# A change to a kernel

A Trainium2 kernel in Tile for eight cores. Each change is traced through the code before it is run; then its result is given, and at the end why.

## The inputs

From the reference program:

~~~python
D_MODEL = 1024
BATCH = 1
SEQ = 1024
DEPTH = 2
N_META = 16
BLOCK = 128
MLA_HEADS = 4
Q_LORA = 256
KV_LORA = 256
QK_NOPE = 128
QK_ROPE = 64
QK_HEAD = QK_NOPE + QK_ROPE
V_HEAD = 128
MLA_WIDTH = MLA_HEADS * V_HEAD
RET_HEADS = 4
RET_HEAD = 128
RET_WIDTH = RET_HEADS * RET_HEAD
MIX_WIDTH = MLA_WIDTH + RET_WIDTH
IN_SIZES = (Q_LORA, KV_LORA, QK_ROPE, RET_WIDTH, RET_WIDTH, RET_WIDTH, RET_WIDTH)
N_IN = sum(IN_SIZES)
D_FF = -(-(8 * D_MODEL) // (3 * 256)) * 256
ROPE_BASE = 10000.0
EPS = 1e-6
NEG_INF = -1e30
kernel_name = "hybrid_mla_retention_swiglu"
_drawn_inputs = setup_float32
def setup_float32(seed: int = 0) -> dict:
    key = jax.random.key(0)
    ks = jax.random.split(key, 20)
    def w(k, shape, fan_in):
        return jax.random.normal(k, shape, jnp.float32) * fan_in ** -0.5
    def gain(k, shape):
        return 1.0 + 0.02 * jax.random.normal(k, shape, jnp.float32)
    return {
        "x": jax.random.normal(ks[0], (BATCH, SEQ, D_MODEL), jnp.float32),
        "meta_tokens": jax.random.normal(ks[1], (N_META, D_MODEL), jnp.float32),
        "attn_norm_g": gain(ks[2], (DEPTH, D_MODEL)),
        "w_in": w(ks[3], (DEPTH, D_MODEL, N_IN), D_MODEL),
        "q_a_norm_g": gain(ks[4], (DEPTH, Q_LORA)),
        "w_q_b": w(ks[5], (DEPTH, Q_LORA, MLA_HEADS * QK_HEAD), Q_LORA),
        "kv_a_norm_g": gain(ks[6], (DEPTH, KV_LORA)),
        "w_kv_b": w(ks[7], (DEPTH, KV_LORA, MLA_HEADS * (QK_NOPE + V_HEAD)), KV_LORA),
        "q_norm_g": gain(ks[8], (DEPTH, QK_HEAD)),
        "k_norm_g": gain(ks[9], (DEPTH, QK_HEAD)),
        "mla_out_norm_g": gain(ks[10], (DEPTH, MLA_WIDTH)),
        "ret_norm_g": gain(ks[11], (DEPTH, RET_WIDTH)),
        "ret_norm_b": 0.02 * jax.random.normal(ks[12], (DEPTH, RET_WIDTH), jnp.float32),
        "w_out": w(ks[13], (DEPTH, MIX_WIDTH, D_MODEL), MIX_WIDTH),
        "ffn_norm_g": gain(ks[14], (DEPTH, D_MODEL)),
        "w_gate_up": w(ks[15], (DEPTH, D_MODEL, 2 * D_FF), D_MODEL),
        "w_down": w(ks[16], (DEPTH, D_FF, D_MODEL), D_FF),
    }
def setup_float32(seed=0):
    import zlib
    import numpy as np
    out = dict(_drawn_inputs(seed))
    spreads = {}
    factors = {'q_a_norm_g': 4.605,
     'q_norm_g': 4.995,
     'k_norm_g': 4.458,
     'mla_out_norm_g': 3.331,
     'ret_norm_g': 6.061,
     'ret_norm_b': 5.621,
     'ffn_norm_g': 3.393}
    for name, (base, spread) in spreads.items():
        noise = np.random.default_rng([zlib.crc32(name.encode()), seed]).standard_normal(out[name].shape)
        drawn = base * np.exp(spread * noise) if base else spread * noise
        out[name] = __import__('jax').numpy.asarray(drawn.astype(out[name].dtype))
    for name, factor in factors.items():
        out[name] = (out[name] * factor).astype(out[name].dtype)
    return out
def setup_inputs():
    return {k: jnp.asarray(v).astype(jnp.bfloat16) for k, v in setup_float32(0).items()}
~~~

## The kernel

This version passes the check below. Parts that the changes do not touch are left out, as marked.

~~~python
import ml_dtypes
import numpy as np
import concourse.bass as bass
import concourse.tile as tile
from concourse import mybir
F32 = mybir.dt.float32
BF = mybir.dt.bfloat16
FH = mybir.dt.float16
ACT = mybir.ActivationFunctionType
ALU = mybir.AluOpType
AX = mybir.AxisListType
ALL = ("core_a", "core_b", "hbm")
GROUPS = [list(range(8))]
T = 130
EPS = 1e-6
# ... lines 16 to 18 left out
def host_tables():
# ... lines 20 to 22 left out
    ks = 128.0 ** -0.5
    t = {}
    rope = np.zeros((8, 128, 4, T), np.float32)
# ... lines 26 to 32 left out
    for c in range(8):
# ... lines 34 to 36 left out
        rope[c, :, 0] = np.tile(np.cos(am).T, (4, 1))
        rope[c, :, 1] = np.tile(np.sin(am).T, (4, 1))
        rope[c, :, 2] = np.tile(np.cos(ar).T, (2, 1))
        rope[c, :, 3] = np.tile(np.sin(ar).T, (2, 1))
# ... lines 41 to 58 left out
    xi = np.broadcast_to(np.stack([np.exp((idx + 1) * lg[h]) for h in range(4)])[None], (128, 4, 128))
    zeta = np.stack([np.exp((127 - idx) * lg[h]) * ks for h in range(4)], 1)
# ... lines 61 to 67 left out
    def rot(D, n):
        m = np.zeros((128, 128))
        for b in range(n):
            for i in range(D // 2):
                m[b * D + i, b * D + i + D // 2] = -1.0
                m[b * D + i + D // 2, b * D + i] = 1.0
        return m
# ... lines 75 to 88 left out
def kernel(tc, ins, outs):
    nc = tc.nc
    V, S, G, P, SY = nc.vector, nc.scalar, nc.gpsimd, nc.tensor, nc.sync
    tabs = {k: nc.inline_tensor(np.ascontiguousarray(v), name="tab_" + k) for k, v in host_tables().items()}
# ... lines 93 to 95 left out
    with ExitStack() as st:
        cp = st.enter_context(tc.sbuf_pool(name="cst", bufs=1))
        wp = st.enter_context(tc.sbuf_pool(name="wts", bufs=1))
        ap_ = st.enter_context(tc.sbuf_pool(name="act", bufs=1))
        pp = st.enter_context(tc.psum_pool(name="ps", bufs=1))
        def mm(shape=(128, 512), dt=F32, n=None):
            return pp.tile(list(shape), dt, name="mm", tag="mm", bufs=4)
        def big(shape, dt=F32):
            return pp.tile(list(shape), dt, name="big", tag="big", bufs=2)
        SH = {"kh16": ("x16", 2), "rv16": ("x16", 2), "qh16": ("x16", 2), "rk_": ("rn", 1), "rqn": ("rn", 1), "sqn": ("sqn", 1),
              "sqn2": ("sqn", 1), "xt": ("b2k", 2), "mt": ("b2k", 2), "sq": ("b2k", 2), "om": ("b2k", 2), "hT": ("hg", 1), "identf": ("on", 2)}
        def act(name, shape, dt, bufs=1):
            tag, bufs = SH.get(name, (name, bufs))
# ... lines 109 to 126 stand in the diff
        V.memset(ga2[:], 0.0)
        gb = cp.tile([40, 128], BF, name="gb")
        off = {"k_norm_g": 8, "q_norm_g": 10}
        S.dma_start(out=ga2[0:4, 0:128], in_=ins["kv_a_norm_g"].rearrange("l (k p) -> (l k) p", p=128))
        SY.dma_start(out=ga2[8:10, 0:192], in_=ins["k_norm_g"][:, :])
        mats = cp.tile([128, 640], FH, name="mats")
        S.dma_start(out=mats[:], in_=tabs["mats"][:, :])
        pc = cp.tile([128, 164], F32, name="pc")
        G.dma_start(out=pc[:], in_=tabs["percore"][bass.ds(pid * 128, 128), :])
        mask = cp.tile([128, 1024], BF, name="mask")
# ... lines 137 to 143 stand in the diff
            G.dma_start(out=gb[r:r + k, :], in_=ins[n].rearrange("l (k p) -> (l k) p", p=128))
            off[n] = r
            r += k
        ident = mats[:, 0:128]
        r64T, r128T, dupT, rdupT = [mats[:, 128 * i:128 * i + 128] for i in range(1, 5)]
        o1024, o256, o1 = [ones[:, 128 * i:128 * i + 128] for i in range(3)]
        opar = [ones[:, 384 + 128 * i:512 + 128 * i] for i in range(2)]
        identb = ones[:, 640:768]
        dec = cst[:, 0:512]
# ... lines 153 to 181 stand in the diff
        V.memset(pmz2[:], 0.0)
        qmz = cp.tile([128, 3, 4, 32], FH, name="qmz")
        V.memset(qmz[:], 0.0)
        sz = cp.tile([128, 2, 128], FH, name="sz")
        V.memset(sz[:], 0.0)
        mallv = cp.tile([128, 512], FH, name="mallv")
# ... lines 188 to 193 stand in the diff
            w = {}
            win = ins["w_in"][l].rearrange("(k p) n -> p k n", p=128)
            wa = wp.tile([128, 8, 576], BF, name="wa", tag="wa", bufs=1)
            SY.dma_start(out=wa[:, :, 256:576], in_=win[:, :, 256:576])
            wkv = wp.tile([128, 2, 1024], BF, name="wkv", tag="wkv", bufs=1)
            SY.dma_start(out=wkv[:], in_=ins["w_kv_b"][l].rearrange("(k p) n -> p k n", p=128))
            SY.dma_start(out=wa[:, :, 0:256], in_=win[:, :, 0:256])
            wq = wp.tile([128, 2, 768], BF, name="wq", tag="wq", bufs=1)
            w["a"], w["kv"], w["q"] = wa, wkv, wq
            for i, nm in ((1, "rk"), (2, "rv"), (0, "rq"), (3, "rg")):
# ... lines 204 to 217 left out
        def fload(l, w):
# ... lines 219 to 231 left out
        def powm(o, i, eps):
            S.activation(o, i, ACT.Ln, bias=epsc[:, 0:1] if eps == EPS else epsc[:, 1:2])
            S.activation(o, o, ACT.Exp, scale=-0.5)
        GRP = ((0, 3), (3, 3), (6, 2))
        class Norm:
            def __init__(self, gain, TT):
# ... lines 238 to 240 left out
                self.ps = None
            def feed(self, a, n):
                TT = self.TT
                S.activation(self.sq[:, a:a + n, 0:TT], h[:, a:a + n, 0:TT], ACT.Square)
                if self.ps is None:
                    self.ps = mm([128, T])
                for k in range(a, a + n):
                    P.matmul(self.ps[:, 0:TT], o1024, self.sq[:, k, 0:TT], start=k == 0, stop=k == 7)
            def scale(self, a, n, eng):
                eng.tensor_tensor(self.hg[:, a:a + n, 0:self.TT], h[:, a:a + n, 0:self.TT],
# ... lines 251 to 256 stand in the diff
                for a in range(0, 6, 2):
                    V.tensor_tensor(hn[:, a:a + 2, 0:TT], self.hg[:, a:a + 2, 0:TT],
                                    bc(rs[:, 0:TT].unsqueeze(1), [128, 2, TT]), op=ALU.mult)
                for k in (6, 7):
                    V.scalar_tensor_tensor(hn[:, k, 0:TT], h[:, k, 0:TT], self.gain[:, k:k + 1], rs[:, 0:TT], op0=ALU.mult, op1=ALU.mult)
                return hn
        def lin(ps, w, c0, n, src, t0, t1):
# ... lines 264 to 277 stand in the diff
            hn = na.finish()
# ... lines 279 to 339 stand in the diff
                P.matmul(pvm[:], ckn[:, k, 128:130], wv[:, k, :, 128:256], start=k == 0, stop=k == 1)
            S.copy(mvsend[:], pvm[:])
            with tc.collective(replica_groups=GROUPS, shared_outs=[KT[:], VA[:], mallv[:]], sems=4, stream="kv") as cc:
                inc = []
                for j in range(2):
                    inc.append(cc.remote_dma_broadcast_einops(KT[:, j].rearrange("p r a t -> p r (a t)"),
                                                              ksend[:, j].rearrange("p a t -> p (a t)"),
                                                              remote_sem=cc.sems[j], repeat="R p f -> S p R f"))
                i3 = cc.remote_dma_broadcast_einops(mallv[0:16, :], mvsend[:], remote_sem=cc.sems[3], repeat="R p f -> S (R p) f")
                inc.append(cc.remote_dma_broadcast_einops(VA[:], vsend[:], remote_sem=cc.sems[2], repeat="R p f -> S p R f"))
                for j in range(2):
# ... lines 351 to 441 stand in the diff
                P.transpose(pv2[:, i, :], rv16[:, i, 0:128], ident)
            S.copy(rv[:], pv2[:])
            pm = mm([2, 8, 128], FH)
            for i in range(4):
# ... lines 446 to 451 stand in the diff
            usend = act("usend", [128, 512], FH)
            S.copy(usend[:], pu[:].rearrange("p a f -> p (a f)"))
            with tc.collective(replica_groups=GROUPS, shared_outs=[mall[:], UA[:]], sems=2, stream="u") as cc:
                i1 = cc.remote_dma_broadcast_einops(mall[0:16].rearrange("p a f -> p (a f)"), msend[:].rearrange("p a f -> p (a f)"),
                                                    remote_sem=cc.sems[0], repeat="R p f -> S (R p) f")
# ... lines 457 to 491 stand in the diff
            smm = act("smm", [128, 4, 16], F32)
            nb = act("nb", [128, 4], F32)
            ssum = act("ssum", [128, 8], F32)
            oss = act("oss", [128, 8], F32)
            y = act("y", [128, 8, T], FH)
            hd = {}
            def metascores():
                psm_ = mm([128, 4, 16])
                for hh in range(4):
                    P.matmul(psm_[:, hh, :], qn[:, hh, 0:128], KT[:, hh // 2, :, hh % 2, 128:130], start=True, stop=False)
                    P.matmul(psm_[:, hh, :], qrz[:, hh, 0:128], KT[:, hh // 2, :, 2, 128:130], start=False, stop=True)
                V.tensor_reduce(mx[:], psm_[:], axis=AX.X, op=ALU.max)
                S.copy(smm[:], psm_[:])
            def scores(hh):
# ... lines 506 to 514 left out
            def probs(hh):
                pr_ = act("pr_", [128, 1024], FH, bufs=2)
                S.activation(pr_[:], hd["S", hh][:], ACT.Exp, bias=nb[:, hh:hh + 1], scale=sc, accum_out=ssum[:, hh:hh + 1])
                S.activation(pmz2[:, hh % 2, 0:16], smm[:, hh, :], ACT.Exp, bias=nb[:, hh:hh + 1], scale=sc, accum_out=ssum[:, 4 + hh:5 + hh])
                s_ = ssum[:, hh:hh + 1]
                G.tensor_tensor(s_, s_, ssum[:, 4 + hh:5 + hh], op=ALU.add)
                G.tensor_scalar(oss[:, 4 + hh:5 + hh], s_, s_, EPS, op0=ALU.mult, op1=ALU.mult)
                hd["P", hh] = pr_
            def turn(hh):
# ... lines 524 to 530 left out
                V.tensor_copy(out=ptm[:], in_=hd["X"][:, hh, :])
                hd["T", hh] = (pt, ptm)
            def values(hh):
                pt, ptm = hd["T", hh]
                po = hd["O"][:, hh, :]
                P.matmul(po, ptm[:], mallv[:, 128 * hh:128 * hh + 128], start=True, stop=False)
                for i in range(8):
                    P.matmul(po, pt[:, i, :], VA[:, i, 128 * hh:128 * hh + 128], start=False, stop=i == 7)
# ... lines 539 to 546 left out
            def onorm(hh):
                hd["N", hh] = rms_rows(hd["O"][:, hh, :], oss[:, 4 + hh:5 + hh], oss[:, hh:hh + 1], "on")
            def yout(hh):
                P.transpose(hd["X"][:, 4 + hh, :], hd["N", hh][:], ident)
                S.activation(y[:, hh, 0:128], hd["X"][:, 4 + hh, :], ACT.Copy, scale=GB[:, mo + hh:mo + hh + 1])
            def stack(src, nm):
                ps = mm([128, 128])
# ... lines 554 to 571 left out
            def metastate():
                kmz = act("kmz", [128, 4, 128], FH)
                G.tensor_tensor(kmz[:], mall[:, 0, :].rearrange("p (h d) -> p h d", h=4), bc(zeta[:, 4:8].unsqueeze(2), [128, 4, 128]), op=ALU.mult)
                pu0 = mm([128, 4, 128])
                for i in range(4):
                    P.matmul(pu0[:, i, :], kmz[:, i, :], mall[:, 1, 128 * i:128 * i + 128], start=True, stop=True)
                u0 = act("u0", [128, 4, 128], FH)
                S.copy(u0[:], pu0[:])
                return u0
            def state(u0):
                pst_ = mm([128, 4, 128])
                for i in range(4):
                    P.matmul(pst_[:, i, :], diag[:, i, :], u0[:, i, :], start=True, stop=False)
                    for c in range(8):
                        P.matmul(pst_[:, i, :], diag[:, 4 * c + 4 + i, :], UA[:, c, 128 * i:128 * i + 128], start=False, stop=c == 7)
                sst = act("sst", [128, 4, 128], FH)
                S.copy(sst[:], pst_[:])
                return sst
            def cross(sst):
                por = mm([128, 4, 128])
                for i in range(4):
                    P.matmul(por[:, i, :], srt[:, i, :], rv[:, i, :], start=True, stop=False)
                    P.matmul(por[:, i, :], qx[:, i, :], sst[:, i, :], start=False, stop=True)
                return gnorm(por, 4, "orn")
            def yret(orn):
                prT = mm([128, 4, 128], FH)
                for i in range(4):
                    P.transpose(prT[:, i, :], orn[:, i, :], ident)
                tt = act("tt", [128, 4, 128], F32)
                V.tensor_tensor(tt[:], prT[:], sg[:, :, 0:128], op=ALU.mult)
                V.tensor_tensor(y[:, 4:8, 0:128], tt[:], sgb[:, :, 0:128], op=ALU.add)
            def mq_scores():
                for i, src in enumerate((qn, qrz, qh)):
                    G.tensor_copy(out=qmz[:, i, :, 0:2], in_=src[:, :, 128:130])
                qm = [qmz[:, i].rearrange("p h i -> p (h i)") for i in range(3)]
# ... lines 607 to 615 left out
                sume = act("sume", [128, 3], F32)
# ... lines 617 to 620 left out
            def mq_ret(qm):
# ... lines 622 to 630 left out
            def mq_out():
# ... lines 632 to 636 left out
                pom = mm([128, 2, 128])
# ... lines 638 to 640 left out
            def mq_norm(pom, sume):
                onm = rms_rows(pom[:, 0, :], sume[:, 1:2], sume[:, 2:3], "onm")
                orm = gnorm(pom[:, 1:2, :], 1, "orm")
                return onm, orm
            def mq_y(onm, orm):
                pmT = mm([128, 2, 128], FH)
                P.transpose(pmT[:, 0, :], onm[:], ident)
                P.transpose(pmT[:, 1, :], orm[:, 0, :], ident)
                v0 = pmT[:, 0, :].rearrange("p (h i) -> p h i", h=4)
                v1 = pmT[:, 1, :].rearrange("p (h i) -> p h i", h=4)
                V.tensor_tensor(y[:, 0:4, 128:130], v0[:, :, 0:2], bc(GB[:, mo:mo + 4].unsqueeze(2), [128, 4, 2]), op=ALU.mult)
# ... lines 652 to 719 stand in the diff
                    nf.scale(o0, n, (G, V)[g])
            hf = nf.finish()
            aa = act("aa", [128, 22, T], BF)
            for i in range(11):
                pg = mm([128, 2, T])
                pu_ = mm([128, 2, T])
                for j in range(2):
                    lin(pg[:, j, 0:TQ], w["g%d" % i], 128 * j, 128, hf, 0, TQ)
                for j in range(2):
                    lin(pu_[:, j, 0:TQ], w["g%d" % i], 256 + 128 * j, 128, hf, 0, TQ)
                th = act("th", [128, 2, T], F32, bufs=2)
# ... lines 731 to 734 left out
            if first:
                pre = S.preload_act_table_set("natural_log_exp_and_others")
                tc.add_manual_dep(pre.ins, last_tanh.ins.name, mybir.DependencyInfo(mybir.DependencyClass.NoSync, mybir.DependencyReason.DATA),
                                  reason="table order")
                w2 = wload(1)
                na = Norm(GN[:, 8:16], T)
                pg3 = acc3()
                def down(g, ks):
                    o0, n = GRP[g]
                    for k in ks:
# ... lines 745 to 759 stand in the diff
                        na.scale(o0, n, (G, V)[g])
                w = w2
        identf = act("identf", [128, 128], F32)
        V.tensor_copy(out=identf[:], in_=identb)
        hT = act("hT", [128, 1024], F32)
        for a in range(2):
# ... lines 766 to 768 left out
            S.copy(hT[:, 512 * a:512 * a + 512], pf[:].rearrange("p a f -> p (a f)"))
# ... lines 770 to 789 left out
~~~

## The check

Each version is built for the chip and then run in the instruction-level simulator with its race detector on. The run must end, and the outputs must be finite and agree with the reference within bounds. A version can fail by a data race, a semaphore race, a deadlock, NaN or inf, wrong values, a read of memory that it has not written, or a refusal by the build. The simulator fills memory that was never written with NaN and refuses most reads of bytes that still belong to an earlier tile. Tile gives a tile its slot at its first write; tiles of one tag take their slots in the order in which the code first writes them, while other ready work may be reordered; a deadlock over slots is found when the kernel is built.

## Change 1, to the kernel above

~~~diff
--- before.py
+++ after.py
@@ -109,18 +109,25 @@
             return ap_.tile(list(shape), dt, name=name, tag=tag, bufs=bufs)
         def bc(ap, shape):
             return ap.to_broadcast(list(shape))
-        S.preload_act_table_set("natural_log_exp_and_others")
+        st.enter_context(tc.manual_schedule(engines={mybir.EngineType.PE, mybir.EngineType.Activation, mybir.EngineType.DVE}))
+        ones = cp.tile([128, 768], BF, name="ones")
+        S.dma_start(out=ones[:], in_=tabs["ones"][:, :])
+        xt = act("xt", [128, 1024], BF)
+        SY.dma_start(out=xt[:], in_=ins["x"][0])
+        dum = cp.tile([128, 512], BF, name="dum")
+        V.memset(dum[:], 0.0)
         epsc = cp.tile([128, 2], F32, name="epsc")
         V.memset(epsc[:, 0:1], EPS)
         V.memset(epsc[:, 1:2], 192 * EPS)
-        xt = act("xt", [128, 1024], BF)
-        SY.dma_start(out=xt[:], in_=ins["x"][0])
-        ones = cp.tile([128, 768], BF, name="ones")
-        S.dma_start(out=ones[:], in_=tabs["ones"][:, :])
+        def warm(n):
+            pw = mm([128, 512])
+            for i in range(n):
+                P.matmul(pw[:], dum[:, 0:128], dum[:], start=True, stop=True)
         ga1 = cp.tile([16, 128], BF, name="ga1")
         SY.dma_start(out=ga1[:], in_=ins["attn_norm_g"].rearrange("l (k p) -> (l k) p", p=128))
         mt = act("mt", [2, 1024], BF)
         S.dma_start(out=mt[:], in_=ins["meta_tokens"][:, :])
+        S.preload_act_table_set("natural_log_exp_and_others")
         rope = cp.tile([128, 4, T], F32, name="rope")
         G.dma_start(out=rope[:].rearrange("p a t -> p (a t)"), in_=tabs["rope"][bass.ds(pid * 128, 128), :])
         ga2 = cp.tile([12, 256], BF, name="ga2")
@@ -137,7 +144,6 @@
         G.dma_start(out=mask[:], in_=tabs["mask"][bass.ds(pid * 128, 128), :])
         S.dma_start(out=ga2[4:8, 0:128], in_=ins["q_a_norm_g"].rearrange("l (k p) -> (l k) p", p=128))
         S.dma_start(out=ga2[10:12, 0:192], in_=ins["q_norm_g"][:, :])
-        V.tensor_copy(out=ga2[:, 192:256], in_=ga2[:, 128:192])
         cst = cp.tile([128, 1544], FH, name="cst")
         r = 0
         for n, k in (("mla_out_norm_g", 8), ("ret_norm_g", 8), ("ret_norm_b", 8), ("ffn_norm_g", 16)):
@@ -153,29 +159,6 @@
         xi = cst[:, 512:1024]
         reph = cst[:, 1032:1544]
         mmask, mdec = pc[:, 36:100], pc[:, 100:164]
-        h = cp.tile([128, 8, T], F32, name="h")
-        pst = mm([128, 8, 128], BF)
-        for k in range(8):
-            P.transpose(pst[:, k, :], xt[:, k * 128:(k + 1) * 128], identb)
-        V.tensor_copy(out=h[:, :, 0:128], in_=pst[:])
-        psm = mm([128, 8, 2], BF)
-        for k in range(8):
-            P.transpose(psm[:, k, :], mt[:, k * 128:(k + 1) * 128], identb[0:2, 0:2])
-        V.tensor_copy(out=h[:, :, 128:130], in_=psm[:])
-        gs = {}
-        def gains(nm, g_, n, w_=1):
-            gf = cp.tile([128, w_, n], F32, name=nm + "f")
-            pg = mm([128, w_, n], BF)
-            for i in range(w_):
-                P.transpose(pg[:, i], g_[:, 128 * i:128 * i + 128], identb[0:n, 0:n])
-            V.tensor_copy(out=gf[:], in_=pg[:])
-            return gf[:].rearrange("p w n -> p (w n)")
-        GN = gains("ga1", ga1, 16)
-        zeta = cp.tile([128, 8], F32, name="zeta")
-        diag = cp.tile([128, 36, 128], FH, name="diag")
-        def late_consts():
-            for i in range(36):
-                V.tensor_scalar(diag[:, i, :], ident, pc[:, i:i + 1], None, op0=ALU.mult)
         qrz = cp.tile([128, 4, T], FH, name="qrz")
         V.memset(qrz[:], 0.0)
         pmz2 = cp.tile([128, 2, 128], FH, name="pmz2")
@@ -188,6 +171,30 @@
         G.memset(mallv[:], 0.0)
         mall = cp.tile([128, 2, 512], FH, name="mall")
         G.memset(mall[:], 0.0)
+        zeta = cp.tile([128, 8], F32, name="zeta")
+        diag = cp.tile([128, 36, 128], FH, name="diag")
+        def gains(nm, g_, n, w_=1):
+            gf = cp.tile([128, w_, n], F32, name=nm + "f")
+            pg = mm([128, w_, n], BF)
+            for i in range(w_):
+                P.transpose(pg[:, i], g_[:, 128 * i:128 * i + 128], identb[0:n, 0:n])
+            V.tensor_copy(out=gf[:], in_=pg[:])
+            return gf[:].rearrange("p w n -> p (w n)")
+        def diags(a, b):
+            for i in range(a, b):
+                V.tensor_scalar(diag[:, i, :], ident, pc[:, i:i + 1], None, op0=ALU.mult)
+        h = cp.tile([128, 8, T], F32, name="h")
+        warm(5)
+        psm = mm([128, 8, 2], BF)
+        pst = [mm([128, 4, 128], BF), mm([128, 4, 128], BF)]
+        for k in range(8):
+            P.transpose(pst[k // 4][:, k % 4, :], xt[:, k * 128:(k + 1) * 128], identb)
+        for k in range(8):
+            P.transpose(psm[:, k, :], mt[:, k * 128:(k + 1) * 128], identb[0:2, 0:2])
+        V.tensor_copy(out=h[:, 0:4, 0:128], in_=pst[0][:])
+        S.copy(h[:, 4:8, 0:128], pst[1][:])
+        V.tensor_copy(out=h[:, :, 128:130], in_=psm[:])
+        GN = gains("ga1", ga1, 16)
         def ring(name, shape, tag="ring", bufs=7):
             return wp.tile(list(shape), BF, name=name, tag=tag, bufs=bufs)
         def wload(l):
@@ -251,6 +258,7 @@
                                 bc(self.gain[:, a:a + n].unsqueeze(2), [128, n, self.TT]), op=ALU.mult)
             def finish(self):
                 TT = self.TT
+                warm(4)
                 hn = act("hn", [128, 8, T], FH)
                 rs = act("rs", [128, T], F32)
                 powm(rs[:, 0:TT], self.ps[:, 0:TT], EPS)
@@ -264,14 +272,13 @@
             for k in range(8):
                 P.matmul(ps, w[:, k, c0:c0 + n], src[:, k, t0:t1], start=k == 0, stop=k == 7)
         na = Norm(GN[:, 0:8], T)
-        for a in (0, 4):
-            na.feed(a, 4)
+        w = wload(0)
+        na.feed(0, 4)
+        na.feed(4, 4)
+        warm(3)
         na.scale(0, 3, V)
         na.scale(3, 3, V)
-        w = wload(0)
-        GA = gains("ga2", ga2, 12, 2)
         S.dma_start(out=cst[:], in_=tabs["cst"][:, :])
-        V.tensor_copy(out=zeta[:], in_=cst[:, 1024:1032])
         for l in range(2):
             first = l == 0
             TQ = T if first else 128
@@ -279,61 +286,98 @@
             KT = wp.tile([128, 2, 8, 3, T], FH, name="KT", tag="kt", bufs=1)
             VA = wp.tile([128, 8, 512], FH, name="VA", tag="vu", bufs=2)
             UA = wp.tile([128, 8, 512], FH, name="UA", tag="vu", bufs=2)
-            pkv = mm([128, 3, T])
-            for i in range(2):
-                lin(pkv[:, i, :], w["a"], 256 + 128 * i, 128, hn, 0, T)
-            lin(pkv[0:64, 2, :], w["a"], 512, 64, hn, 0, T)
+            ko, qo = off["k_norm_g"], off["q_norm_g"]
+            go, bo = off["ret_norm_g"] + 4 * l, off["ret_norm_b"] + 4 * l
+            def two(t, j, TT):
+                return t[:, j, 0:2 * T].rearrange("p (a t) -> p a t", a=2)[:, :, 0:TT]
+            def linear(w_, nm_, TT, js, pb):
+                for j in js:
+                    for i in range(2):
+                        lin(two(pb, j, TT)[:, i], w_[nm_], 256 * j + 128 * i, 128, hn, 0, TT)
             sqk = act("sqk", [128, 3, T], BF)
-            S.activation(sqk[:, 0:2, :], pkv[:, 0:2, :], ACT.Square)
-            pss = mm([128, T])
-            for k in range(2):
-                P.matmul(pss[:], o256, sqk[:, k, :], start=k == 0, stop=k == 1)
+            sqq = act("sqq", [128, 2, T], BF)
+            ckn = act("ckn", [128, 2, T], FH)
+            cqn = act("cqn", [128, 2, T], FH)
+            kpe = act("kpe", [64, T], FH)
             rkv = act("rkv", [128, T], F32)
-            powm(rkv[:], pss[:], EPS)
-            S.activation(sqk[0:64, 2, :], pkv[0:64, 2, :], ACT.Square)
-            ckn = act("ckn", [128, 2, T], FH)
-            for k in range(2):
-                V.scalar_tensor_tensor(ckn[:, k, :], pkv[:, k, :], GA[:, 2 * l + k:2 * l + k + 1], rkv[:],
-                                       op0=ALU.mult, op1=ALU.mult)
-            ko = off["k_norm_g"]
-            kpe = act("kpe", [64, T], FH)
-            V.tensor_scalar(kpe[:], pkv[0:64, 2, :], GA[0:64, 12 + ko + l:13 + ko + l], None, op0=ALU.mult)
+            rq_ = act("rq_", [128, T], F32)
             ksend = act("ksend", [128, 2, 3, T], FH)
             vsend = act("vsend", [128, 512], FH)
             msend = act("msend", [2, 2, 512], FH)
             mvsend = act("mvsend", [2, 512], FH)
             rk_ = act("rk_", [128, 4, T], F32)
             sqn = act("sqn", [128, 4, T], BF)
+            rqn = act("rqn", [128, 4, T], F32)
+            sqn2 = act("sqn2", [128, 4, T], BF)
+            sqr = act("sqr", [128, 2, T], BF)
+            qn = act("qn", [128, 4, T], FH)
+            qr16 = act("qr16", [128, 2, T], FH)
+            kr = act("kr", [128, 2, T], F32)
+            krr = act("krr", [128, T], F32)
+            kh = act("kh", [128, 4, T], FH)
+            qh = act("qh", [128, 4, T], FH)
+            kh16 = act("kh16", [128, 4, T], FH)
+            rv16 = act("rv16", [128, 4, T], FH)
+            pkv = mm([128, 3, T])
+            for i in range(2):
+                lin(pkv[:, i, :], w["a"], 256 + 128 * i, 128, hn, 0, T)
+            lin(pkv[0:64, 2, :], w["a"], 512, 64, hn, 0, T)
+            S.activation(sqk[:, 0:2, :], pkv[:, 0:2, :], ACT.Square)
+            if first:
+                V.tensor_copy(out=ga2[:, 192:256], in_=ga2[:, 128:192])
+                GA = gains("ga2", ga2, 12, 2)
+            V.tensor_scalar(kpe[:], pkv[0:64, 2, :], GA[0:64, 12 + ko + l:13 + ko + l], None, op0=ALU.mult)
+            pcq = mm([128, 2, T])
+            for i in range(2):
+                lin(pcq[:, i, 0:TQ], w["a"], 128 * i, 128, hn, 0, TQ)
+            pss = mm([128, T])
+            for k in range(2):
+                P.matmul(pss[:], o256, sqk[:, k, :], start=k == 0, stop=k == 1)
+            powm(rkv[:], pss[:], EPS)
+            S.activation(sqk[0:64, 2, :], pkv[0:64, 2, :], ACT.Square)
+            S.activation(sqq[:, :, 0:TQ], pcq[:, :, 0:TQ], ACT.Square)
+            for k in range(2):
+                V.scalar_tensor_tensor(ckn[:, k, :], pkv[:, k, :], GA[:, 2 * l + k:2 * l + k + 1], rkv[:], op0=ALU.mult, op1=ALU.mult)
+            prd = mm([128, 2, T])
+            P.matmul(prd[:, 0, :], dupT[0:64, :], kpe[:], start=True, stop=True)
+            P.matmul(prd[:, 1, :], rdupT[0:64, :], kpe[:], start=True, stop=True)
+            for i in range(2):
+                V.tensor_tensor(kr[:, i, :], prd[:, i, :], rope[:, i, :], op=ALU.mult)
+            V.tensor_tensor(krr[:], kr[:, 0, :], kr[:, 1, :], op=ALU.add)
+            prk = big([128, 2, 512])
+            if first:
+                warm(2)
+            else:
+                linear(w, "rk", T, (0,), prk)
+            pss2 = mm([128, T])
+            for k in range(2):
+                P.matmul(pss2[:, 0:TQ], o256, sqq[:, k, 0:TQ], start=k == 0, stop=k == 1)
+            powm(rq_[:, 0:TQ], pss2[:, 0:TQ], EPS)
+            for k in range(2):
+                V.scalar_tensor_tensor(cqn[:, k, 0:TQ], pcq[:, k, 0:TQ], GA[:, 4 + 2 * l + k:5 + 2 * l + k], rq_[:, 0:TQ],
+                                       op0=ALU.mult, op1=ALU.mult)
             pk = big([128, 2, 512])
             for j in range(2):
                 for i in range(2):
                     hh = 2 * j + i
                     for k in range(2):
-                        P.matmul(pk[:, j, i * T:i * T + T], w["kv"][:, k, hh * 256:hh * 256 + 128], ckn[:, k, :], start=k == 0, stop=k == 1)
-                S.activation(sqn[:, 2 * j:2 * j + 2, :], pk[:, j, 0:2 * T].rearrange("p (a t) -> p a t", a=2), ACT.Square)
-            prd = mm([128, 2, T])
-            P.matmul(prd[:, 0, :], dupT[0:64, :], kpe[:], start=True, stop=True)
-            P.matmul(prd[:, 1, :], rdupT[0:64, :], kpe[:], start=True, stop=True)
-            kr = act("kr", [128, 2, T], F32)
-            V.tensor_tensor(kr[:, 0, :], prd[:, 0, :], rope[:, 0, :], op=ALU.mult)
-            V.tensor_tensor(kr[:, 1, :], prd[:, 1, :], rope[:, 1, :], op=ALU.mult)
-            krr = act("krr", [128, T], F32)
-            V.tensor_tensor(krr[:], kr[:, 0, :], kr[:, 1, :], op=ALU.add)
+                        P.matmul(two(pk, j, T)[:, i], w["kv"][:, k, hh * 256:hh * 256 + 128], ckn[:, k, :], start=k == 0, stop=k == 1)
+                S.activation(sqn[:, 2 * j:2 * j + 2, :], two(pk, j, T), ACT.Square)
+            wv = w["kv"][:, :, :].rearrange("p k (h c) -> p k h c", h=4)
+            pv = mm([128, 512])
+            for k in range(2):
+                P.matmul(pv[:], ckn[:, k, 0:128], wv[:, k, :, 128:256], start=k == 0, stop=k == 1)
             for j in range(2):
                 psk = mm([128, 2, T])
                 for i in range(2):
                     P.matmul(psk[:, i, :], o1, sqn[:, 2 * j + i, :], start=True, stop=False)
                     P.matmul(psk[:, i, :], o1[0:64, :], sqk[0:64, 2, :], start=False, stop=True)
                 powm(rk_[:, 2 * j:2 * j + 2, :], psk[:], 192 * EPS)
-                V.scalar_tensor_tensor(ksend[:, j, 0:2, :], pk[:, j, 0:2 * T].rearrange("p (a t) -> p a t", a=2), GA[:, ko + l:ko + l + 1],
+                V.scalar_tensor_tensor(ksend[:, j, 0:2, :], two(pk, j, T), GA[:, ko + l:ko + l + 1],
                                        rk_[:, 2 * j:2 * j + 2, :], op0=ALU.mult, op1=ALU.mult)
                 for p_ in range(2):
                     sl = slice(64 * p_, 64 * p_ + 64)
                     V.tensor_tensor(ksend[sl, j, 2, :], krr[sl, :], rk_[sl, 2 * j + p_, :], op=ALU.mult)
-            wv = w["kv"][:, :, :].rearrange("p k (h c) -> p k h c", h=4)
-            pv = mm([128, 512])
-            for k in range(2):
-                P.matmul(pv[:], ckn[:, k, 0:128], wv[:, k, :, 128:256], start=k == 0, stop=k == 1)
             S.copy(vsend[:], pv[:])
             pvm = mm([2, 512])
             for k in range(2):
@@ -351,91 +395,61 @@
                     cc.wait_inc(cc.sems[j], inc[j], acquire=[KT[:, j]])
                 cc.wait_inc(cc.sems[3], i3, acquire=[mallv[:]])
                 cc.wait_inc(cc.sems[2], inc[2], acquire=[VA[:]])
-            pcq = mm([128, 2, T])
-            for i in range(2):
-                lin(pcq[:, i, 0:TQ], w["a"], 128 * i, 128, hn, 0, TQ)
-            qo = off["q_norm_g"]
-            sqq = act("sqq", [128, 2, T], BF)
-            S.activation(sqq[:, :, 0:TQ], pcq[:, :, 0:TQ], ACT.Square)
-            pss = mm([128, T])
-            for k in range(2):
-                P.matmul(pss[:, 0:TQ], o256, sqq[:, k, 0:TQ], start=k == 0, stop=k == 1)
-            rq_ = act("rq_", [128, T], F32)
-            powm(rq_[:, 0:TQ], pss[:, 0:TQ], EPS)
-            cqn = act("cqn", [128, 2, T], FH)
-            for k in range(2):
-                V.scalar_tensor_tensor(cqn[:, k, 0:TQ], pcq[:, k, 0:TQ], GA[:, 4 + 2 * l + k:5 + 2 * l + k], rq_[:, 0:TQ],
-                                       op0=ALU.mult, op1=ALU.mult)
+            fload(l, w)
             pqr = mm([128, 2, T])
             for j in range(2):
                 for k in range(2):
                     P.matmul(pqr[:, j, 0:TQ], w["q"][:, k, 512 + 128 * j:640 + 128 * j], cqn[:, k, 0:TQ], start=k == 0, stop=k == 1)
-            sqr = act("sqr", [128, 2, T], BF)
             S.activation(sqr[:, :, 0:TQ], pqr[:, :, 0:TQ], ACT.Square)
-            rqn = act("rqn", [128, 4, T], F32)
-            qn = act("qn", [128, 4, T], FH)
-            sqn2 = act("sqn2", [128, 4, T], BF)
+            linear(w, "rk", T, (0, 1) if first else (1,), prk)
             pq = big([128, 2, 512])
             for j in range(2):
-                pqj = pq[:, j, 0:2 * T].rearrange("p (a t) -> p a t", a=2)
                 for i in range(2):
                     hh = 2 * j + i
                     for k in range(2):
-                        P.matmul(pqj[:, i, 0:TQ], w["q"][:, k, hh * 128:hh * 128 + 128], cqn[:, k, 0:TQ], start=k == 0, stop=k == 1)
-                S.activation(sqn2[:, 2 * j:2 * j + 2, 0:TQ], pqj[:, :, 0:TQ], ACT.Square)
+                        P.matmul(two(pq, j, TQ)[:, i], w["q"][:, k, hh * 128:hh * 128 + 128], cqn[:, k, 0:TQ], start=k == 0, stop=k == 1)
+                S.activation(sqn2[:, 2 * j:2 * j + 2, 0:TQ], two(pq, j, TQ), ACT.Square)
+            for j in range(2):
+                S.copy(kh16[:, 2 * j:2 * j + 2, :], two(prk, j, T))
+            def rot(src, j, TT):
+                pr = mm([128, 2, T])
+                for i in range(2):
+                    P.matmul(pr[:, i, 0:TT], r128T, src[:, 2 * j + i, 0:TT], start=True, stop=True)
+                return pr
+            def rope_out(o, ps, pr, j, TT, eng):
+                t1 = act("t1", [128, 2, T], F32, bufs=2)
+                t2 = act("t2", [128, 2, T], F32, bufs=2)
+                V.tensor_tensor(t1[:, :, 0:TT], ps, bc(rope[:, 2:3, 0:TT], [128, 2, TT]), op=ALU.mult)
+                V.tensor_tensor(t2[:, :, 0:TT], pr[:, :, 0:TT], bc(rope[:, 3:4, 0:TT], [128, 2, TT]), op=ALU.mult)
+                eng.tensor_tensor(o[:, 2 * j:2 * j + 2, 0:TT], t1[:, :, 0:TT], t2[:, :, 0:TT], op=ALU.add)
+            for j in range(2):
                 psq = mm([128, 2, T])
                 for i in range(2):
                     P.matmul(psq[:, i, 0:TQ], o1, sqn2[:, 2 * j + i, 0:TQ], start=True, stop=False)
                     P.matmul(psq[:, i, 0:TQ], opar[i], sqr[:, j, 0:TQ], start=False, stop=True)
                 powm(rqn[:, 2 * j:2 * j + 2, 0:TQ], psq[:, :, 0:TQ], 192 * EPS)
-                V.scalar_tensor_tensor(qn[:, 2 * j:2 * j + 2, 0:TQ], pqj[:, :, 0:TQ], GA[:, qo + l:qo + l + 1],
+            prv = big([128, 2, 512])
+            linear(w, "rv", T, (0,), prv)
+            S.copy(rv16[:, 0:2, :], two(prv, 0, T))
+            for j in range(2):
+                pr = rot(kh16, j, T)
+                rope_out(kh, two(prk, j, T), pr, j, T, V)
+            for j in range(2):
+                V.scalar_tensor_tensor(qn[:, 2 * j:2 * j + 2, 0:TQ], two(pq, j, TQ), GA[:, qo + l:qo + l + 1],
                                        rqn[:, 2 * j:2 * j + 2, 0:TQ], op0=ALU.mult, op1=ALU.mult)
-            qr16 = act("qr16", [128, 2, T], FH)
             for p_ in range(2):
                 sl = slice(64 * p_, 64 * p_ + 64)
                 V.scalar_tensor_tensor(qr16[sl, :, 0:TQ], pqr[sl, :, 0:TQ], GA[sl, 12 + qo + l:13 + qo + l], rqn[sl, p_::2, 0:TQ],
                                        op0=ALU.mult, op1=ALU.mult)
-            prt = mm([128, 2, T])
-            for j in range(2):
-                P.matmul(prt[:, j, 0:TQ], r64T, qr16[:, j, 0:TQ], start=True, stop=True)
-            t1 = act("t1", [128, 2, T], F32, bufs=2)
-            t2 = act("t2", [128, 2, T], F32, bufs=2)
-            V.tensor_tensor(t1[:, :, 0:TQ], qr16[:, :, 0:TQ], bc(rope[:, 0:1, 0:TQ], [128, 2, TQ]), op=ALU.mult)
-            V.tensor_tensor(t2[:, :, 0:TQ], prt[:, :, 0:TQ], bc(rope[:, 1:2, 0:TQ], [128, 2, TQ]), op=ALU.mult)
-            for p_ in range(2):
-                sl = slice(64 * p_, 64 * p_ + 64)
-                V.tensor_tensor(qrz[sl, p_::2, 0:TQ], t1[sl, :, 0:TQ], t2[sl, :, 0:TQ], op=ALU.add)
-            def rope_ret(wt, nm, TT):
-                xr = act(nm + "16", [128, 4, T], FH)
-                o = act(nm, [128, 4, T], FH)
-                pb = big([128, 2, 512])
-                for j in range(2):
-                    ps = pb[:, j, 0:2 * T].rearrange("p (a t) -> p a t", a=2)
-                    for i in range(2):
-                        lin(ps[:, i, 0:TT], wt, 256 * j + 128 * i, 128, hn, 0, TT)
-                    S.copy(xr[:, 2 * j:2 * j + 2, 0:TT], ps[:, :, 0:TT])
-                    pr = mm([128, 2, T])
-                    for i in range(2):
-                        P.matmul(pr[:, i, 0:TT], r128T, xr[:, 2 * j + i, 0:TT], start=True, stop=True)
-                    t1 = act("t1", [128, 2, T], F32, bufs=2)
-                    t2 = act("t2", [128, 2, T], F32, bufs=2)
-                    V.tensor_tensor(t1[:, :, 0:TT], ps[:, :, 0:TT], bc(rope[:, 2:3, 0:TT], [128, 2, TT]), op=ALU.mult)
-                    V.tensor_tensor(t2[:, :, 0:TT], pr[:, :, 0:TT], bc(rope[:, 3:4, 0:TT], [128, 2, TT]), op=ALU.mult)
-                    (G if nm == "qh" else V).tensor_tensor(o[:, 2 * j:2 * j + 2, 0:TT], t1[:, :, 0:TT], t2[:, :, 0:TT], op=ALU.add)
-                return o
-            kh = rope_ret(w["rk"], "kh", T)
-            rv16 = act("rv16", [128, 4, T], FH)
-            pb = big([128, 2, 512])
-            for j in range(2):
-                ps = pb[:, j, 0:2 * T].rearrange("p (a t) -> p a t", a=2)
-                for i in range(2):
-                    lin(ps[:, i, :], w["rv"], 256 * j + 128 * i, 128, hn, 0, T)
-                S.copy(rv16[:, 2 * j:2 * j + 2, :], ps)
+            linear(w, "rv", T, (1,), prv)
+            S.copy(rv16[:, 2:4, :], two(prv, 1, T))
             kz = act("kz", [128, 4, 128], FH)
             rv = act("rv", [128, 4, 128], FH)
             pkt = mm([128, 4, 128], FH)
             for i in range(4):
                 P.transpose(pkt[:, i, :], kh[:, i, 0:128], ident)
+            if first:
+                V.tensor_copy(out=zeta[:], in_=cst[:, 1024:1032])
             V.tensor_tensor(kz[:], pkt[:], bc(zeta[:, 0:4].unsqueeze(2), [128, 4, 128]), op=ALU.mult)
             pv2 = mm([128, 4, 128], FH)
             for i in range(4):
@@ -446,6 +460,8 @@
                 P.transpose(pm[:, i, :], kh[:, i, 128:130], ident)
                 P.transpose(pm[:, 4 + i, :], rv16[:, i, 128:130], ident)
             S.copy(msend[:].rearrange("p a f -> p (a f)"), pm[:].rearrange("p a f -> p (a f)"))
+            prq = big([128, 2, 512])
+            linear(w, "rq", TQ, (0,), prq)
             pu = mm([128, 4, 128])
             for i in range(4):
                 P.matmul(pu[:, i, :], kz[:, i, :], rv[:, i, :], start=True, stop=True)
@@ -457,35 +473,51 @@
                 i2 = cc.remote_dma_broadcast_einops(UA[:], usend[:], remote_sem=cc.sems[1], repeat="R p f -> S p R f")
                 cc.wait_inc(cc.sems[0], i1, acquire=[mall[:]])
                 cc.wait_inc(cc.sems[1], i2, acquire=[UA[:]])
-            fload(l, w)
+            prt = mm([128, 2, T])
+            for j in range(2):
+                P.matmul(prt[:, j, 0:TQ], r64T, qr16[:, j, 0:TQ], start=True, stop=True)
+            t1 = act("t1", [128, 2, T], F32, bufs=2)
+            t2 = act("t2", [128, 2, T], F32, bufs=2)
+            V.tensor_tensor(t1[:, :, 0:TQ], qr16[:, :, 0:TQ], bc(rope[:, 0:1, 0:TQ], [128, 2, TQ]), op=ALU.mult)
+            V.tensor_tensor(t2[:, :, 0:TQ], prt[:, :, 0:TQ], bc(rope[:, 1:2, 0:TQ], [128, 2, TQ]), op=ALU.mult)
+            for p_ in range(2):
+                sl = slice(64 * p_, 64 * p_ + 64)
+                V.tensor_tensor(qrz[sl, p_::2, 0:TQ], t1[sl, :, 0:TQ], t2[sl, :, 0:TQ], op=ALU.add)
+            linear(w, "rq", TQ, (1,), prq)
+            qh16 = act("qh16", [128, 4, T], FH)
+            for j in range(2):
+                S.copy(qh16[:, 2 * j:2 * j + 2, 0:TQ], two(prq, j, TQ))
+            prg = big([128, 2, 512])
+            linear(w, "rg", TQ, (0,), prg)
+            for j in range(2):
+                pr = rot(qh16, j, TQ)
+                rope_out(qh, two(prq, j, TQ), pr, j, TQ, G)
+            qx = act("qx", [128, 4, 128], FH)
+            G.tensor_tensor(qx[:], qh[:, :, 0:128], xi.rearrange("p (h t) -> p h t", h=4), op=ALU.mult)
+            linear(w, "rg", TQ, (1,), prg)
+            sg = act("sg", [128, 4, T], F32)
+            sgb = act("sgb", [128, 4, T], F32)
+            for j in range(2):
+                V.tensor_scalar(sg[:, 2 * j:2 * j + 2, 0:TQ], two(prg, j, TQ), -40.0, None, op0=ALU.max)
             if first:
                 GB = gains("gb", gb, 40)
-                late_consts()
-            qh = rope_ret(w["rq"], "qh", TQ)
-            qx = act("qx", [128, 4, 128], FH)
-            G.tensor_tensor(qx[:], qh[:, :, 0:128], xi.rearrange("p (h t) -> p h t", h=4), op=ALU.mult)
+                diags(0, 36)
+            def silu_gate():
+                for j in range(2):
+                    th = act("th", [128, 2, T], F32, bufs=2)
+                    sj = sg[:, 2 * j:2 * j + 2, 0:TQ]
+                    S.activation(th[:, :, 0:TQ], sj, ACT.Exp, scale=-1.0)
+                    S.activation(th[:, :, 0:TQ], th[:, :, 0:TQ], ACT.Ln, bias=1.0)
+                    S.activation(th[:, :, 0:TQ], th[:, :, 0:TQ], ACT.Exp, scale=-1.0)
+                    G.tensor_tensor(sj, th[:, :, 0:TQ], sj, op=ALU.mult)
+                G.tensor_tensor(sgb[:, :, 0:TQ], sg[:, :, 0:TQ], bc(GB[:, bo:bo + 4].unsqueeze(2), [128, 4, TQ]), op=ALU.mult)
+                G.tensor_tensor(sg[:, :, 0:TQ], sg[:, :, 0:TQ], bc(GB[:, go:go + 4].unsqueeze(2), [128, 4, TQ]), op=ALU.mult)
+            silu_gate()
             psr = mm([128, 4, 128])
             for i in range(4):
                 P.matmul(psr[:, i, :], kh[:, i, 0:128], qh[:, i, 0:128], start=True, stop=True)
             srt = act("srt", [128, 4, 128], FH)
             V.tensor_tensor(srt[:], psr[:], dec.rearrange("p (h t) -> p h t", h=4), op=ALU.mult)
-            sg = act("sg", [128, 4, T], F32)
-            go, bo = off["ret_norm_g"] + 4 * l, off["ret_norm_b"] + 4 * l
-            pb = big([128, 2, 512])
-            for j in range(2):
-                ps = pb[:, j, 0:2 * T].rearrange("p (a t) -> p a t", a=2)
-                for i in range(2):
-                    lin(ps[:, i, 0:TQ], w["rg"], 256 * j + 128 * i, 128, hn, 0, TQ)
-                th = act("th", [128, 2, T], F32, bufs=2)
-                sj = sg[:, 2 * j:2 * j + 2, 0:TQ]
-                V.tensor_scalar(sj, ps[:, :, 0:TQ], -40.0, None, op0=ALU.max)
-                S.activation(th[:, :, 0:TQ], sj, ACT.Exp, scale=-1.0)
-                S.activation(th[:, :, 0:TQ], th[:, :, 0:TQ], ACT.Ln, bias=1.0)
-                S.activation(th[:, :, 0:TQ], th[:, :, 0:TQ], ACT.Exp, scale=-1.0)
-                G.tensor_tensor(sj, th[:, :, 0:TQ], sj, op=ALU.mult)
-            sgb = act("sgb", [128, 4, T], F32)
-            G.tensor_tensor(sgb[:, :, 0:TQ], sg[:, :, 0:TQ], bc(GB[:, bo:bo + 4].unsqueeze(2), [128, 4, TQ]), op=ALU.mult)
-            G.tensor_tensor(sg[:, :, 0:TQ], sg[:, :, 0:TQ], bc(GB[:, go:go + 4].unsqueeze(2), [128, 4, TQ]), op=ALU.mult)
             sc = float(192.0 ** 0.5)
             mo = off["mla_out_norm_g"] + 4 * l
             mx = act("mx", [128, 4], F32)
@@ -652,68 +684,67 @@
                 tm = act("tm", [128, 4, 2], F32)
                 V.tensor_tensor(tm[:], v1[:, :, 0:2], sg[:, :, 128:130], op=ALU.mult)
                 V.tensor_tensor(y[:, 4:8, 128:130], tm[:], sgb[:, :, 128:130], op=ALU.add)
-            with tc.manual_schedule(engines={mybir.EngineType.PE, mybir.EngineType.Activation, mybir.EngineType.DVE}):
-                metascores()
-                scores(0)
-                scores(1)
-                probs(0)
-                if first:
-                    qm, sume = mq_scores()
-                hd["X"] = mm([128, 8, 128], FH)
-                hd["O"] = mm([128, 4, 128])
-                turn(0)
-                probs(1)
-                scores(2)
-                values(0)
-                turn(1)
-                onorm(0)
-                probs(2)
-                scores(3)
-                u0 = metastate()
-                values(1)
-                yout(0)
-                if first:
-                    mq_ret(qm)
-                turn(2)
-                onorm(1)
-                probs(3)
-                sst = state(u0)
-                values(2)
-                yout(1)
-                orn = cross(sst)
-                turn(3)
-                onorm(2)
-                values(3)
-                yout(2)
-                yret(orn)
-                if first:
-                    pom = mq_out()
-                    onorm(3)
-                    onm, orm = mq_norm(pom, sume)
-                else:
-                    onorm(3)
+            metascores()
+            scores(0)
+            scores(1)
+            probs(0)
+            if first:
+                qm, sume = mq_scores()
+            hd["X"] = mm([128, 8, 128], FH)
+            hd["O"] = mm([128, 4, 128])
+            turn(0)
+            probs(1)
+            scores(2)
+            values(0)
+            turn(1)
+            onorm(0)
+            probs(2)
+            scores(3)
+            u0 = metastate()
+            values(1)
+            yout(0)
+            if first:
+                mq_ret(qm)
+            turn(2)
+            onorm(1)
+            probs(3)
+            sst = state(u0)
+            values(2)
+            yout(1)
+            orn = cross(sst)
+            turn(3)
+            onorm(2)
+            values(3)
+            yout(2)
+            yret(orn)
+            if first:
+                pom = mq_out()
+                onorm(3)
+                onm, orm = mq_norm(pom, sume)
+            else:
+                onorm(3)
             def acc3():
                 pa, pb = big([128, 2, 512]), big([128, 2, 512])
                 return [(pa[:, 0], pa[:, 1], pb[:, 0])[g][:, 0:3 * T].rearrange("p (a t) -> p a t", a=3) for g in range(3)]
             nf = Norm(GB[:, off["ffn_norm_g"] + 8 * l:off["ffn_norm_g"] + 8 * l + 8], TQ)
             pg3 = acc3()
             order = (4, 5, 6, 7, 0, 1, 2, 3)
-            def wout(ks):
-                for g, (o0, n) in enumerate(GRP):
+            def wout(ks, gs=(0, 1, 2)):
+                for g in gs:
+                    o0, n = GRP[g]
                     for k in ks:
                         for i in range(n):
                             oc = o0 + i
                             wt = w["o0"][:, k - 4] if k >= 4 else w["o1"][:, k]
                             P.matmul(pg3[g][:, i, 0:TQ], wt[:, 128 * oc:128 * oc + 128], y[:, k, 0:TQ], start=k == 4 and i == 0, stop=k == 3 and i == n - 1)
-            with tc.manual_schedule(engines={mybir.EngineType.PE}):
-                if first:
-                    mq_y(onm, orm)
-                wout(order[0:4])
-                wout(order[4:7])
-                yout(3)
-            with tc.manual_schedule(engines={mybir.EngineType.PE}):
-                wout(order[7:8])
+            if first:
+                mq_y(onm, orm)
+            wout(order[0:4])
+            wout(order[4:7])
+            warm(2)
+            yout(3)
             for g, (o0, n) in enumerate(GRP):
+                wout(order[7:8], (g,))
                 V.tensor_tensor(h[:, o0:o0 + n, 0:TQ], h[:, o0:o0 + n, 0:TQ], pg3[g][:, 0:n, 0:TQ], op=ALU.add)
                 nf.feed(o0, n)
                 if g < 2:
@@ -745,15 +776,13 @@
                         for i in range(n):
                             P.matmul(pg3[g][:, i, :], w["d%d" % (k // 4)][:, k % 4, 128 * (o0 + i):128 * (o0 + i) + 128], aa[:, k, :],
                                      start=k == 0 and i == 0, stop=k == 21 and i == n - 1)
-                with tc.manual_schedule(engines={mybir.EngineType.PE}):
-                    for g in range(3):
-                        down(g, range(1))
+                for g in range(3):
+                    down(g, range(1))
                 for k in range(1, 16):
                     for g in range(3):
                         down(g, range(k, k + 1))
                 for g, (o0, n) in enumerate(GRP):
-                    with tc.manual_schedule(engines={mybir.EngineType.PE}):
-                        down(g, range(16, 22))
+                    down(g, range(16, 22))
                     V.scalar_tensor_tensor(h[:, o0:o0 + n, :], pg3[g][:, 0:n, :], 0.5, h[:, o0:o0 + n, :], op0=ALU.mult, op1=ALU.add)
                     na.feed(o0, n)
                     if g < 2:
~~~

### Trace

1. Hunks in order.
   - Preamble: `tc.manual_schedule(engines={PE, Activation, DVE})` is entered on `st`, so it covers everything after it. New SBUF tile `dum`, and a helper `warm` that takes one `mm` slot. The table preload moves.
   - The `ga2` copy moves later. `h`, the transposes and `gains` move; `pst` becomes two half-bank tiles.
   - `finish` gains `warm(4)`. `wload(0)` moves before the feeds. `zeta` and `GA` move into the layer loop.
   - The large hunk hoists SBUF tiles, adds `two` and `linear`, and interleaves `pcq`, `pss2`, `prk`, `pk` (tags `mm` and `big`).
   - After the kv collective: `fload` moves up, and `prk`, `pq`, `prv` (tag `big`) are interleaved with `rot` and `rope_out`.
   - `prq` is allocated before `pu`. After the u collective come `prt`, `qh16`, `prg` and `silu_gate`.
   - The attention and down hunks drop inner manual blocks; `wout` gains `gs`.

2. Early constants. `V.memset(dum[:], 0.0)` writes all 512 bf16 columns before `P.matmul(pw[:], dum[:, 0:128], dum[:], ...)`. Output is [128, 512] fp32, exactly one bank. `pw` is read by nobody, so its release depends only on its own matmuls. `warm(5)` then hands its slot on. `psm` is requested before `pst`, but the first writes are pst[0], pst[1], psm. With pw that makes four tiles for `bufs=4`. The three copies out follow in DVE and ACT order with no later PE work needed, and `GN`'s fifth tile takes pw's freed slot. This closes.

3. `ga2[:, 192:256]` is now copied inside `if first:` immediately before `gains("ga2", ga2, 12, 2)` reads it. `V.memset(ga2[:], 0.0)` precedes it for unfilled columns, and Tile orders the copy after the loading DMAs. `GA` is bound before its first use in `kpe`. `zeta` is filled from `cst[:, 1024:1032]` before `kz` reads it, and `S.dma_start(out=cst[:], ...)` is issued before the loop. Closed by those lines.

4. `mm` in the kv phase, layer 0. First writes: pkv, GA's pg, pcq, pss, prd, pw of `warm(2)`, pss2. The pg copy is on DVE ahead of `kpe`. ACT's `sqk` reads pkv, needing only earlier PE work. When prd is written, pg must be gone: its only reader is a DVE copy that depends on the PE transposes before it. When pw is written, the live candidates are pkv, pcq, pss, prd. pss frees after its `powm` on ACT, whose inputs are already issued. pkv frees after the ckn operations, which wait on `rkv`. prd then frees after the `kr` products. No reader of pss, pkv or prd waits on a later PE instruction, so pw and pss2 obtain slots.

5. `big` first writes, layer 0. `def big` fixes `bufs=2`, each [128, 2, 512] fp32 = 4 KiB per partition, two banks. `prk = big(...)` is named first, but with `first` true only `warm(2)` runs, so the first write order is pk, prk, pq, prv, prq, prg.
   - pk takes slot 0. Its readers are the `sqn` squares and the two `ksend` operations.
   - prk takes slot 1 at `linear(w, "rk", T, (0, 1) if first else (1,), prk)`.
   - pq takes slot 0 once `ksend` j=1 has read pk. Those depend on psk, issued on PE well before pq. That closes.

6. Can prv get a slot? The lines, in order:
   - `prv = big([128, 2, 512])`, then `linear(w, "rv", T, (0,), prv)`: 16 PE matmuls.
   - then `pr = rot(kh16, j, T)` and `rope_out(kh, two(prk, j, T), pr, j, T, V)` for j = 0, 1.
   - then the `qn` operations reading `two(pq, j, TQ)` for j = 0, 1.
   
   At prv's first matmul the two slots are held by prk and pq. Either one must be fully read.

7. Readers of prk: the ACT `kh16` copies, which can finish, and `V.tensor_tensor(t1[:, :, 0:TT], ps, ...)` for j = 0 and j = 1. DVE order is t1(0), t2(0), add(0), t1(1), t2(1), add(1). t1(0) may go ahead. t2(0) reads `pr[:, :, 0:TT]`, written by `rot(kh16, 0)` on PE. t1(1), the last reader of prk, stands behind t2(0) on DVE.

   Readers of pq: the `sqn2` squares on ACT, and the `qn` operations on DVE, which stand behind add(1). So pq is later still.

8. On PE, `rot(kh16, 0)` stands behind the 16 matmuls of `linear(w, "rv", T, (0,), prv)`. The cycle: the prv matmul waits for a release of prk (t1(1)) or pq (`qn`); t1(1) waits for t2(0); t2(0) waits for rot(0); rot(0) waits for the prv matmul.

9. Could anything loosen it? DVE and PE are both listed in `manual_schedule`, so neither may pull t1(1) forward nor rot ahead of the rv product. That this keeps program order rests on what the block is for; its implementation is not printed. pk is already gone and cannot offer a third slot. In the old text `rope_ret(w["rk"], ...)` finished its reads before `pb` for rv was requested, and this stretch was outside any manual block. In the new text nothing separates the wait. The tile is one allocation for both j halves, so finishing half 0 releases nothing.

10. Layer 1 differs only in prk's half 0 being computed before pk; at prv the holders are again prk and pq, so the same cycle stands there.

11. Remaining places. prq later needs prk or pq, whose `rope_out` and `qn` readers come before it: no new cycle there. prg needs prv, whose ACT copies precede it. `qh16` shares tag `x16` with kh16 and rv16 at 2 slots; kh16's last PE reader, `rot`, is earlier. `rqn` follows `rk_` on tag `rn`, whose `ksend` readers are earlier. `fload` moved earlier draws on ring slots whose lines are left out, so nothing is concluded from it. `wout(order[7:8], (g,))` keeps its stop on k == 3 and its start on k == 4. `silu_gate` reads `GB` after `if first: GB = gains(...)`; layer 1 keeps the binding.

12. Weighing: the prv slot wait is a certain cycle given program order on PE and DVE. It depends on no timing and would be met when the build assigns slots, before any value is computed. No earlier refusal or unwritten read was found. The forecast is a deadlock over the two `big` slots, with the residual chance resting on how strict the manual schedule is.

Verdict before the run: it deadlocks (chance of passing: 5 in 100).

### Result

The version deadlocked.

~~~text
concourse.bass_interp.DeadlockException: Deadlock detected!
Tile big_510 (needed by I-511, InstMatmult from kernel.py::273) is waiting for a slot of tag 'big' (without tag= or offset=, a tile's tag is its name) of pool 'ps' (bufs=2); all of that tag's slots are held by big_339, big_483.
Tile wg2_406 (needed by I-407, InstDMACopy from kernel.py::230) is waiting for a slot of tag 'ring' of pool 'wts' (bufs=7); all of that tag's slots are held by wg0_400, wg1_403, wo0_211, wo1_213, wrg_209, wrq_207, wrv_205.
Tile wg5_415 (needed by I-416, InstDMACopy from kernel.py::230) is waiting for a slot of tag 'kt' of pool 'wts' (bufs=1); all of that tag's slots are held by KT_247.
Tile wg7_421 (needed by I-422, InstDMACopy from kernel.py::230) is waiting for a slot of tag 'vu' of pool 'wts' (bufs=2); all of that tag's slots are held by VA_248, wg6_418.
If the tiles on a line above must be live at the same time, raise bufs= for their tag or give some of them another tag.
Core 0, ins I-410, InstDMACopy from kernel.py::230 deadlocked waiting for instruction I-407, InstDMACopy from kernel.py::230 to start in instruction I-410
Core 0, ins I-411, InstDMACopy from kernel.py::231 deadlocked waiting for instruction I-407, InstDMACopy from kernel.py::230 to start in instruction I-411
Core 0, ins I-413, InstDMACopy from kernel.py::230 deadlocked waiting for instruction I-410, InstDMACopy from kernel.py::230 to start in instruction I-413
Core 0, ins I-414, InstDMACopy from kernel.py::231 deadlocked waiting for instruction I-410, InstDMACopy from kernel.py::230 to start in instruction I-414
Core 0, ins I-432, InstDMACopy from kernel.py::231 deadlocked waiting for instruction I-428, InstDMACopy from kernels/tile_own_d
~~~

## Trying a fix

Steps 6 to 8 hold: big_510 is prv; big_339 and big_483 are prk and pq. The vu line shows another fault: the early fload gave wg6_418 the slot beside VA_248, before UA's first write. state needs UA before the FFN frees wg6. The message is cut. Both orders need mending.

~~~diff
--- before.py
+++ after.py
@@ -396,5 +396,4 @@
                 cc.wait_inc(cc.sems[3], i3, acquire=[mallv[:]])
                 cc.wait_inc(cc.sems[2], inc[2], acquire=[VA[:]])
-            fload(l, w)
             pqr = mm([128, 2, T])
             for j in range(2):
@@ -429,10 +428,10 @@
                     P.matmul(psq[:, i, 0:TQ], opar[i], sqr[:, j, 0:TQ], start=False, stop=True)
                 powm(rqn[:, 2 * j:2 * j + 2, 0:TQ], psq[:, :, 0:TQ], 192 * EPS)
+            for j in range(2):
+                pr = rot(kh16, j, T)
+                rope_out(kh, two(prk, j, T), pr, j, T, V)
             prv = big([128, 2, 512])
             linear(w, "rv", T, (0,), prv)
             S.copy(rv16[:, 0:2, :], two(prv, 0, T))
-            for j in range(2):
-                pr = rot(kh16, j, T)
-                rope_out(kh, two(prk, j, T), pr, j, T, V)
             for j in range(2):
                 V.scalar_tensor_tensor(qn[:, 2 * j:2 * j + 2, 0:TQ], two(pq, j, TQ), GA[:, qo + l:qo + l + 1],
@@ -474,4 +473,5 @@
                 cc.wait_inc(cc.sems[0], i1, acquire=[mall[:]])
                 cc.wait_inc(cc.sems[1], i2, acquire=[UA[:]])
+            fload(l, w)
             prt = mm([128, 2, T])
             for j in range(2):
~~~

Both rot calls now precede prv on PE, so t1(1) can free prk. The mm count holds: pr's second tile finds psq's first released by powm on ACT. UA is written before wg6 and wg7, as in the passing kernel. Risk remains in the left-out attention and fload lines, above all if fload issues from the Activation queue, which now keeps program order. Chance of passing: 77 in 100.

The patched version passed the check.

The run confirms that the two moves together close the deadlock and that nothing they hid fails the check; the patched version was not run on a chip. The patch cures the fault for the check. It gives up the early `fload` and the `rv` product as PE work placed before `rot`. The `fload` move was not run alone, so its need rests on the `vu` line and the printed order. The printed lines show no other place to mend.

## Why change 1 failed

The rule is that, when all slots of its tag are held, a tile's first write must not stand ahead of work on which the release of every one of them depends. It comes from `bufs` together with the written order that `tc.manual_schedule` keeps on PE and DVE. Before the change `rope_ret` finished reading its tile before the next `pb`, outside any manual block. For the second fault, tiles of one tag are first written in code order, and `fload` stood after the u collective, so `UA` came before `wg6`.

On a chip. The build stops while the instructions are being ordered, so no program exists and nothing reaches a chip.

The trace in hindsight. Steps 6 to 8 decided the case, and the 16 matmuls, the 4 KiB of a `big` tile and the layer 0 write order recount correctly. Step 9 rested on an assumption about `manual_schedule`, which the message bears out. Step 10, on layer 1, was not reached by the failing build; the patched version passes with both layers. Step 11 left the moved `fload` open because its lines are not printed. It spoke only of `ring` slots, but the message shows that `fload` also takes slots of `kt` and `vu`. By the printed order its new place is a second deadlock, which the trace missed. `UA` could not take the slot of `VA` either, since `VA` is still read in `values(3)`, which stands on PE behind `state(u0)`. The patched version moves `fload` back behind the u collective.

To carry over. When a change puts PE and DVE in written order and interleaves tiles of one tag, find for each first write beyond `bufs` the readers of each held tile. For at least one of these tiles, none of its reads or writes may stand behind that first write on an engine in written order, and no input of its readers, or of anything before them on such an engine, may depend on work that stands behind that first write. When a block of loads moves, check every tag from which it takes slots.
